# A change to a kernel

A Trainium2 kernel in Tile. Each change is traced through the code before it is run; then its result is given, and at the end why.

## The inputs

From the reference program:

~~~python
D_MODEL = 1024
BATCH = 1
SEQ = 2048
DEPTH = 1
PLE_DIM = 256
D_MIX = D_MODEL
W_GRP = D_MIX // 4
N_HEADS_GRP = 4
HEAD_DIM = W_GRP // N_HEADS_GRP
GMLP_CHUNK = 128
RGLRU_CONV = 4
RGLRU_C = 8.0
HGRN_CHUNK = 64
POOL_WINDOWS = (2, 4, 8, 16)
D_FF = 2816
FFN_CONV = 3
EPS = 1e-6
COLS_A = 2 * W_GRP
COLS_B = 2 * W_GRP
COLS_C = 4 * W_GRP
COLS_D = W_GRP
OFF_B = COLS_A
OFF_C = OFF_B + COLS_B
OFF_D = OFF_C + COLS_C
D_PROJ = OFF_D + COLS_D
kernel_name = "hymba_style_gmlp_rglru_hgrn2_pool_hybrid"
~~~

The reference program's inputs, by name, type and shape:

~~~text
x: float32 [1, 2048, 1024]
p: float32 [1, 1, 2048, 256]
norm1_g: float32 [1, 1024]
w_in: float32 [1, 1024, 2304]
a_ln_g: float32 [1, 256]
a_ln_b: float32 [1, 256]
a_ws: float32 [1, 4, 128, 128]
a_bs: float32 [1, 4, 128]
b_conv_w: float32 [1, 4, 256]
b_conv_b: float32 [1, 256]
b_wa: float32 [1, 4, 64, 64]
b_ba: float32 [1, 256]
b_wx: float32 [1, 4, 64, 64]
b_bx: float32 [1, 256]
b_lam: float32 [1, 256]
c_lb: float32 [1, 256]
c_norm_g: float32 [1, 64]
d_w: float32 [1, 4, 64, 64]
d_scale: float32 [1, 256]
w_out: float32 [1, 1024, 1024]
norm2_g: float32 [1, 1024]
w_up: float32 [1, 1024, 5632]
ffn_conv_w: float32 [1, 3, 5632]
ffn_conv_b: float32 [1, 5632]
w_down: float32 [1, 2816, 1024]
norm3_g: float32 [1, 1024]
w_pe: float32 [1, 256, 1024]
w_pg: float32 [1, 1024, 1024]
final_g: float32 [1024]
~~~

## The kernel

This version passes the check below. Parts that the changes do not touch are left out, as marked.

~~~python
import itertools
from contextlib import ExitStack
from types import SimpleNamespace
import numpy as np
import concourse.bass as bass
import concourse.tile as tile
from concourse import mybir
from concourse.masks import make_identity
from concourse._compat import with_exitstack
F32 = mybir.dt.float32
F32R = mybir.dt.float32r
BF16 = mybir.dt.bfloat16
# ... lines 13 to 16 left out
P = 128
D = 1024
KD = 8
C = 512
NT = 4
FF = 2816
NJ = FF // P
EPS = 1e-6
ZCOL = dict(f0=1280, f1=1408, q0=1024, q1=1152, xb0=512, xb1=640, d0=2048, d1=2176,
            gb0=768, gb1=896, g0=1792, g1=1920, u0=0, u1=128)
ZB = list(ZCOL)
W_Z = {n: i for i, n in enumerate(ZB)}
W_IV = 14
W_OUT = W_IV + 4
W_UP = W_OUT + 8
W_DN = W_UP + 2 * NJ
W_PG = W_DN + NJ
W_PE = W_PG + 8
W_ALL = W_PE + 2
CN = {}
_n = 0
for _name, _w in (("g1", 8), ("g2", 8), ("g3", 8), ("cw", 8), ("cb", 2), ("ba", 2), ("bx", 2), ("lam", 2),
                  ("clb", 2), ("cng", 1), ("ds", 2), ("lg", 2), ("lb", 2), ("fg", 8), ("fw", 132), ("fb", 44)):
    CN[_name] = _n
    _n += _w
NCOL = _n
NK = NJ // 2
AB11, AB12, AB22, AB21, AT2, AT1 = range(6)
DOWN = ("P1", "P6", "P7", "P5", "P3", "P4", "P2", "P2")
@with_exitstack
def trunk(ctx: ExitStack, tc: tile.TileContext, x, pT, wpk, cols, bd, wsT, bsr, masks, invd, out):
    nc = tc.nc
    V, S, G, T = nc.vector, nc.scalar, nc.gpsimd, nc.tensor
    NCH = x.shape[0]
    cst = ctx.enter_context(tc.tile_pool(name="cst", bufs=1))
    sm = ctx.enter_context(tc.tile_pool(name="sm", bufs=2))
    wp = ctx.enter_context(tc.tile_pool(name="wp", bufs=2))
    pm = ctx.enter_context(tc.tile_pool(name="pm", bufs=2, space=PSUM))
    pa = ctx.enter_context(tc.tile_pool(name="pa", bufs=4, space=PSUM))
    px = ctx.enter_context(tc.tile_pool(name="px", bufs=2, space=PSUM))
# ... lines 57 to 62 stand in the diff
    mhalf = cst.tile([P, 32], F32, tag="mhalf", name="mhalf")[:, :16]
    G.memset(mhalf, -0.5)
    ones = cst.tile([P, P], F32, tag="ones", name="ones")
    V.memset(ones, 1.0)
    onesr = cst.tile([P, P], F32R, tag="onesr", name="onesr")
    V.tensor_copy(onesr, ones)
    def cc(name, i=0, n=1):
        return col[:, CN[name] + i:CN[name] + i + n]
    ctx.enter_context(tc.manual_schedule(engines={nc.tensor.engine}))
    order = []
    for c in range(NCH):
        order += [W_Z[n] for n in ("f0", "f1", "q0", "q1")] + [W_IV + i for i in range(4)]
        order += [W_Z[n] for n in ("xb0", "xb1", "d0")]
# ... lines 76 to 81 stand in the diff
    for c in range(NCH):
        order += [W_PG + hf * 4 + kp for hf in range(2) for kp in range(4)]
    order = order[:-4]
    wq, wr, hks, NX = [], [], [], []
    wpos = [0, 0, 0]
    def w_new():
        return wp.tile([P, D], F32, tag="wr", name="wr", bufs=3)
    def w_raw(i, parts=1):
        raw = w_new()
        w = D // parts
        for n in range(parts):
            nc.sync.dma_start(raw[:, n * w:(n + 1) * w], wpk[i, :, n * w:(n + 1) * w])
        return raw
    def w_part(*src):
        raw = w_new()
        for n, (i, h) in enumerate(src):
            nc.sync.dma_start(raw[:, n * C:(n + 1) * C], wpk[i, :, h * C:(h + 1) * C])
        return raw
    def d_load(p, kk):
        r0, r1 = W_DN + 2 * kk, W_DN + 2 * kk + 1
        return dict(P1=lambda: [w_part((r0, 1))], P2=lambda: [w_part((r0, 0))], P4=lambda: [w_part((r1, 1))],
                    P5=lambda: [w_raw(r1)], P7=lambda: [w_part((r0, 1), (r1, 0))],
                    P6=lambda: [w_raw(r1), w_part((r0, 1))], P3=lambda: [w_raw(r1), w_raw(r0)])[p]()
    def d_left(p, t):
        a, a2 = t[0][:, :C], t[0][:, C:]
        if p in ("P5", "P6", "P3"):
            V.tensor_tensor(a, a, a2, op=ALU.add)
        if p == "P7":
            V.tensor_tensor(a, a, a2, op=ALU.subtract)
        if p == "P6":
            V.tensor_tensor(a, a, t[1][:, :C], op=ALU.subtract)
        if p == "P3":
            b = t[1][:, :C]
            V.tensor_tensor(b, b, t[1][:, C:], op=ALU.add)
            V.tensor_tensor(a, b, a, op=ALU.subtract)
        hi, lo = w_tile(name="wh")[:, :C], w_tile(name="wl")[:, :C]
        S.activation(hi, a, AF.Copy)
        V.tensor_tensor(lo, a, hi.bitcast(F32), op=ALU.subtract)
# ... lines 120 to 126 stand in the diff
        wpos[0] += 1
    def w_tile(dt=F32R, name="wh"):
        return wp.tile([P, D], dt, tag=name, name=name, bufs=4)
    def w_hl(raw, parts=1, eng=None):
        hi, lo = w_tile(name="wh"), w_tile(name="wl")
        w = D // parts
        for i in range(parts):
            S.activation(hi[:, i * w:(i + 1) * w], raw[:, i * w:(i + 1) * w], AF.Copy)
        for i in range(parts):
            sl = slice(i * w, (i + 1) * w)
            (eng or V).tensor_tensor(lo[:, sl], raw[:, sl], hi[:, sl].bitcast(F32), op=ALU.subtract)
        return hi, lo
    def w_up(g, v):
        H = D // 2
        a11, a12, a21, a22 = g[:, :H], g[:, H:], v[:, :H], v[:, H:]
        x1 = w_hl(g)
        sa = hks[1].tile([P, D], F32, tag="sw", name="sa", bufs=1)
        s2, s1 = sa[:, :H], sa[:, H:]
        V.tensor_tensor(s1, a21, a22, op=ALU.add)
        V.tensor_tensor(s2, s1, a11, op=ALU.subtract)
        x2 = w_hl(sa)
        V.tensor_tensor(s2, a12, s2, op=ALU.subtract)
        V.tensor_tensor(s1, a11, a21, op=ALU.subtract)
        hl = [hks[1].tile([P, H], F32R, tag=t, name=t, bufs=1) for t in ("w5h", "w5l")]
# ... lines 151 to 173 stand in the diff
    def w_ahead(eng=None):
        def ready():
            n = wpos[1]
            if n == len(order):
                return False
            u = is_up(n)
            return n < wpos[2] + (2 if u else 3) and (not u or len(hks) > 1)
        while ready():
            w_load_to(wpos[1] + 1)
            w_split(eng)
        n = wpos[1]
        w_load_to(n + (1 if is_up(n) else 2))
    def w_next(expect):
        w_ahead()
        return w_take(expect)
    def w_take(expect):
        wpos[2] += 1
        i, hi, lo = wq.pop(0)
        assert i == expect, (i, expect)
        return hi, lo
    def hkt(name):
        return hks[0].tile([P, C], F32R, tag="hk", name=name)
    def split(src, name, eng=None, mk=None):
        mk = mk or hkt
        hi = mk(name + "h")
        S.activation(hi, src, AF.Copy)
        lo = mk(name + "l")
        (eng or G).tensor_tensor(lo, src, hi.bitcast(F32), op=ALU.subtract)
        return hi, lo
    def block_k(ps, w, hT, k, terms=((1, 0), (0, 1), (0, 0))):
        ks = slice(k * P, (k + 1) * P)
        for i, (a, b) in enumerate(terms):
            T.matmul(ps, w[a][:, ks], hT[k][b], start=(k == 0 and i == 0), stop=(k == KD - 1 and i == 2))
    def block(wi, hT):
        wh, wl = w_next(wi)
        ps = pm.tile([P, C], F32, tag="mm", name="mm")
        for k in range(KD):
            block_k(ps, (wh, wl), hT, k)
        return ps
    def moving(acc, wi, act, first, last, tokens=False, ts=slice(0, C)):
        mul4(acc, w_next(wi), act, first, last, tokens, ts)
    def mul4(acc, w, act, first, last, tokens=False, ts=slice(0, C)):
        wh, wl = w
        for i in range(4):
            for k in range(2):
                ah, al = (a[:, ts] for a in act[k])
                f, l = first and k == 0, last and k == 1
                sl = slice(i * P, (i + 1) * P)
                if tokens:
                    wsl = slice(k * C, (k + 1) * C)
                    T.matmul(acc[i], al[:, sl], wh[:, wsl], start=f, stop=False)
                    T.matmul(acc[i], ah[:, sl], wl[:, wsl], start=False, stop=False)
                    T.matmul(acc[i], ah[:, sl], wh[:, wsl], start=False, stop=l)
                else:
                    wsl = slice(k * C + i * P, k * C + (i + 1) * P)
                    T.matmul(acc[i][:, ts], wl[:, wsl], ah, start=f, stop=False)
                    T.matmul(acc[i][:, ts], wh[:, wsl], al, start=False, stop=False)
                    T.matmul(acc[i][:, ts], wh[:, wsl], ah, start=False, stop=l)
    def acc4(n=NT):
        return [pa.tile([P, C], F32, tag="acc", name="acc") for _ in range(n)]
    def acc2():
        return [pm.tile([P, C], F32, tag="mm", name="mm") for _ in range(2)]
    banks = itertools.cycle((0, 0, 0, 0, 1, 1, 0, 0, 0, 0, 1, 1))
    def acc6():
        return [(pm.tile([P, C], F32, tag="mm", name="mm") if next(banks) else
                 pa.tile([P, C], F32, tag="acc", name="acc")) for _ in range(4)]
    def acc8():
        return acc2() + acc4() + [px.tile([P, C], F32, tag="mx", name="mx") for _ in range(2)]
    def n_new(nsum, rb, tmp, diag, hl=None):
        t = nsum()
        return SimpleNamespace(sum=t, sums=[t], hl=hl, hls=None, rbt=rb, tmp=tmp, diag=diag, n=0, rtag="rs", late=False)
    def n_sq(N, xb, pool=False):
        sq = N.tmp() if N.n else N.sum
        if pool:
            G.tensor_tensor(sq, xb, xb, op=ALU.mult)
# ... lines 249 to 253 left out
    def n_split(N, eng=None):
        N.hls = split(N.sum, "ns", eng, N.hl)
    def n_ss(N, whole=False, eng=None):
        nt = N.sums[0].shape[1] // P
        ps = px.tile([P, C], F32, tag="mx", name="mx")
        ms = sm.tile([P, 16], F32, tag="ms", name="ms")[:, :nt]
        if N.hls:
            for i, t in enumerate(N.hls):
                T.matmul(ps, onesr, t, start=(i == 0), stop=(i == 1))
            dg = N.tmp().rearrange("p (a b) -> p a b", a=nt)
            V.tensor_tensor(dg, ps.rearrange("p (a b) -> p a b", a=nt),
                            ident.unsqueeze(1).broadcast_to([P, nt, P]), op=ALU.mult)
            V.tensor_reduce(ms, dg, axis=mybir.AxisListType.X, op=ALU.add)
            V.tensor_scalar(ms, ms, 1.0 / D, EPS, op0=ALU.mult, op1=ALU.add)
        else:
            for i in range(nt):
                for t in N.sums:
                    T.matmul(ps[:, i:i + 1], t[:, i * P:(i + 1) * P], ones[:, 0:1], start=(t is N.sums[0]),
                             stop=(t is N.sums[-1]))
            V.tensor_scalar(ms, ps[:, :nt], 1.0 / D, EPS, op0=ALU.mult, op1=ALU.add)
        N.r = sm.tile([P, nt], F32, tag=N.rtag, name="rs", bufs=NCH if N.rtag == "rx" else 2)
        G.tensor_tensor(N.r, ms, mhalf[:, :nt], op=ALU.pow)
        if not N.late:
            n_diag(N, whole, eng)
    def n_diag(N, whole=False, eng=None, tag="r"):
# ... lines 279 to 291 left out
        V.tensor_tensor(rl, r, rh.bitcast(F32), op=ALU.subtract)
        N.d = [(onesr, diag(rh.bitcast(F32), V, F32R)), (onesr, diag(rl, eng or G, F32R))]
    def n_rb(N, psum=False):
        n = N.d[0][1].shape[1]
        ps = px.tile([P, C], F32, tag="mx", name="mx")[:, :n]
        for i, (o, d) in enumerate(N.d):
            T.matmul(ps, o, d, start=(i == 0), stop=(i == len(N.d) - 1))
        N.rb = ps
        if not psum:
            N.rb = N.rbt()[:, :n]
            S.activation(N.rb, ps, AF.Copy)
    def rb_pair(pr, rbp, nd):
        for i in range(2):
            N = NX[2 * pr + i]
            N.diag = nd
            N.rbt = lambda i=i: rbp[:, i]
            n_diag(N, False, V, "rx")
            n_rb(N)
        return rbp
    def n_gain(N, xb, gname, k):
        a = N.tmp()
        V.scalar_tensor_tensor(a, xb, cc(gname, k), N.rb, op0=ALU.mult, op1=ALU.mult)
        return a
    def n_out(N, xb, gname, k, hkt=None, eng=None):
        return split(n_gain(N, xb, gname, k), "hT", eng, hkt)
    def gained(ps, g, name):
        hi = hkt(name + "h")
        S.activation(hi, ps, AF.Identity, scale=g)
        lo = hkt(name + "l")
        V.scalar_tensor_tensor(lo, ps, g, hi.bitcast(F32), op0=ALU.mult, op1=ALU.subtract)
        return hi, lo
    with ExitStack() as st:
        hk = st.enter_context(tc.tile_pool(name="hk", bufs=28))
# ... lines 325 to 375 left out
        def n_new1(tag="qk"):
            sr = mt("s4", "nl", [P, 2, 16 + C])
            ta = mt("s2", "na", [P, 2, 16 + C])
            tb = mt(tag, "nb")
            tmp = itertools.cycle([ta[:, 0, :C], ta[:, 1, :C], tb[:, 0], tb[:, 1]])
            dg = iter([mt(f"kg{i}", "nd", [P, C], dt=F32R) for i in range(2)])
            hl = iter(())
            if tag == "qk":
                t = mt("xc", "ns", dt=F32R)
                hl = iter([t[:, 0], t[:, 1]])
            return n_new(lambda: sr[:, 0, :C], lambda: sr[:, 1, :C], lambda: next(tmp), lambda dt: next(dg),
                         lambda name: next(hl))
        def c_f(st, fb, ps=None):
# ... lines 389 to 397 left out
        def c_q(st, fb, ps=None):
# ... lines 399 to 474 left out
                ps = pa.tile([P, 2, 2, P], F32, tag="acc", name="acc")
# ... lines 476 to 482 left out
                pkv = pa.tile([P, 2, 2, P], F32, tag="acc", name="acc")
# ... lines 484 to 500 left out
                pso = pa.tile([P, 2, 2, P], F32, tag="acc", name="acc")
# ... lines 502 to 650 left out
                ps = pa.tile([P, C], F32, tag="acc", name="acc")
# ... lines 652 to 681 left out
        def d_in(st, fb):
# ... lines 683 to 696 left out
            lo, up = hs(0), hs(1)
# ... lines 698 to 714 left out
                ps = pa.tile([P, C], F32, tag="acc", name="acc")
                bdmm(ps, 4 + fb, st.ps[fb])
                st.mix[6 + fb] = gained(ps, cc("ds", fb), "mx")
        with tc.manual_schedule(engines={nc.vector.engine, nc.scalar.engine}):
# ... lines 719 to 732 left out
            psf = [pa.tile([P, C], F32, tag="acc", name="acc") for _ in range(2)]
# ... lines 734 to 762 left out
            def scaled(i, ps):
                zs[i] = half("zs")
                V.tensor_tensor(zs[i], ps, N.rb, op=ALU.mult)
# ... lines 766 to 770 left out
            psq.append(block(W_Z["q1"], u1))
# ... lines 772 to 774 left out
            h1 += [n_out(N, xs0[k], "g1", k, eng=V) for k in (2, 3)]
# ... lines 776 to 781 left out
            for h in range(4):
                G.affine_select(out=ws[:, h, :], in_=ws[:, h, :], pattern=[[1, P]], compare_op=ALU.is_ge, fill=0.0,
                                base=0, channel_multiplier=-1)
        bds = [c1.tile([P, 6 * P], F32R, tag=t, name=t) for t in ("bdh", "bdl")]
        S.activation(bds[0], bdr, AF.Copy)
        G.tensor_tensor(bds[1], bdr, bds[0].bitcast(F32), op=ALU.subtract)
        carry = SimpleNamespace(hb=halo_b, hprev=hprev, hd=halo_d)
        sidx = [0]
        for c in range(NCH):
            if c:
# ... lines 792 to 794 left out
                n_ss(NX[c - 1])
# ... lines 796 to 800 left out
            for i, blk in enumerate(blocks):
# ... lines 802 to 830 left out
            more = c + 1 < NCH
# ... lines 832 to 842 left out
            if not more:
                dg = itertools.cycle((0, 1))
                def rb0(i):
                    NX[i].diag = lambda dt: mt(f"kg{next(dg)}", "nd", [P, C], dt=dt)
                    n_diag(NX[i], False, V, "rx")
                    n_rb(NX[i], True)
                steps += [lambda: rb0(0), lambda: rb0(1)]
            if more:
                steps += [lambda: n_ss(N), lambda: n_rb(N)]
                steps += [lambda ks=ks: h1.extend([n_out(N, xs[k], "g1", k) for k in ks])
                          for ks in ((0, 1), (2, 3), (4, 5), (6,), (7,))]
            NX.append(n_new(lambda: sm.tile([P, C], F32, tag="xsum", name="xsum", bufs=1), None, lambda: half("xsq"), None))
            NX[c].rtag, NX[c].late = "rx", True
            for hf in range(2):
                acc = acc4() if hf == 0 else acc2() + acc4(2)
                for i, kp in enumerate((3, 1, 2, 0)):
                    moving(acc, W_OUT + hf * 4 + kp, st.mix[2 * kp:2 * kp + 2], kp == 3, kp == 0)
                    if steps:
                        steps.pop(0)()
                for i in range(4):
                    k = hf * 4 + i
                    xo = xp.tile([P, C], F32, tag="xo", name="xo", bufs=4)
                    nc.sync.dma_start(xo, x[c, :, k])
                    V.tensor_tensor(xo, xo, acc[i], op=ALU.add)
                    nc.sync.dma_start(x1d[c, :, k], xo)
                    n_sq(NX[c], xo)
    with ExitStack() as st:
        c2 = st.enter_context(tc.tile_pool(name="c2", bufs=1, reuse_waits="tile"))
        c3 = st.enter_context(tc.tile_pool(name="c3", bufs=1, reuse_waits="tile"))
        hks.append(c2)
        st.enter_context(tc.manual_schedule(engines={nc.sync.engine}))
        NP = NCH // 2
        hal = c3.tile([P, 2 * NJ, 2], F32, tag="hal", name="hal")
        G.memset(hal, 0.0)
        def At(name, shape=(P, 2, C), dt=F32):
            return c3.tile(list(shape), dt, tag="A", name=name, bufs=6)
        def Ht(name, shape=(P, 2, C), dt=F32):
            return c2.tile(list(shape), dt, tag="hx", name=name, bufs=28)
        def tt(name, dt=F32, tag="t", bufs=4):
            return c2.tile([P, C], dt, tag=tag, name=name, bufs=bufs)
        def gt(name, dt=F32):
            return tt(name, dt, "g", 8)
        def nd(dt):
            return tt("nd", dt)
        def n_new2():
            return n_new(lambda: gt("nsum"), lambda: gt("rb"), lambda: tt("nt"), nd, lambda name: tt(name, F32R))
        def hl2(src, mk, eng=None, name="h"):
            hi = mk(name + "h", dt=F32R)
            S.activation(hi, src, AF.Copy)
            lo = mk(name + "l", dt=F32R)
            (eng or V).tensor_tensor(lo, src, hi.bitcast(F32), op=ALU.subtract)
            return hi, lo
        def halves(hl):
            return [tuple(t[:, i] for t in hl) for i in range(2)]
        def load_p(c):
            raw = At("pr")
            nc.sync.dma_start(raw, pT[:, :, c * C:(c + 1) * C])
            hi, lo = [[gt("p", F32R) for _ in range(2)] for _ in range(2)]
            for k in range(2):
# ... lines 902 to 918 stand in the diff
        def h2_rows(pr, kb):
            rows = []
            for k in (kb, kb + 4):
                r = At("hr")
# ... lines 923 to 947 stand in the diff
            for kb in range(4):
                ks = slice(kb * P, (kb + 1) * P)
                for n, (a, b) in enumerate(((1, 0), (0, 1), (0, 0))):
                    T.matmul(ps, w[a][:, ks], h[kb][b], start=(first and kb == 0 and n == 0),
                             stop=(last and kb == 3 and n == 2), skip_group_check=True)
        def acc1():
            return pa.tile([P, C], F32, tag="acc", name="acc")
        t1s = {}
        def up_blocks(j, w, ops, pend, cg, cv, halo, lt, rt):
            a = pm.tile([P, C], F32, tag="mm", name="mm")
            prod(a, w["A11"], ops["B11"], True, False)
            halo(cg, 0, S.activation(cg[:, lt], a, AF.Copy))
            if pend:
                pend()
            b = acc1()
            prod(b, w["A12"], ops["B21"], True, True)
            V.tensor_tensor(cg[:, lt], cg[:, lt], b, op=ALU.add)
            prod(a, w["S2"], ops["T2"], False, False)
            S.activation(cg[:, rt], a, AF.Copy)
            e = acc1()
            prod(e, w["S1"], ops["T1"], True, False)
            prod(a, w["S3"], ops["T3"], False, True)
            halo(cv, 1, S.activation(cv[:, lt], a, AF.Copy))
            V.tensor_tensor(cv[:, rt], cv[:, lt], e, op=ALU.add)
            c = acc1()
# ... lines 973 to 980 stand in the diff
            cg, cv = rows
            lt, rt = slice(2, 2 + C), slice(2 + C, 2 + 2 * C)
            def halo(r, e, after):
                with tc.issue_after(after.ins):
                    S.activation(r[:, :2], hal[:, 2 * j + e], AF.Copy)
# ... lines 986 to 991 stand in the diff
                seven = ((a, "A11", "B11"), (b, "A12", "B21"), (f, "S4", "B22"), (c, "A22", "T4"), (a2, "S2", "T2"),
                         (e, "S1", "T1"), (a3, "S3", "T3"))
                for kb in range(4):
                    ks = slice(kb * P, (kb + 1) * P)
                    for ps, l, h in seven:
# ... lines 997 to 1002 stand in the diff
                V.tensor_tensor(cg[:, rt], cg[:, lt], a2, op=ALU.add)
                V.tensor_tensor(cv[:, lt], cg[:, rt], a3, op=ALU.add)
                V.tensor_tensor(cg[:, lt], cg[:, lt], b, op=ALU.add)
                V.tensor_tensor(cv[:, rt], cv[:, lt], e, op=ALU.add)
                V.tensor_tensor(cv[:, lt], cv[:, lt], c, op=ALU.add)
                V.tensor_tensor(cg[:, rt], cg[:, rt], e, op=ALU.add)
                V.tensor_tensor(cg[:, rt], cg[:, rt], f, op=ALU.add)
            else:
                a, e = up_blocks(j, w, ops, pend, cg, cv, halo, lt, rt)
            def conv(r, e):
                ch = j + e * NJ
                w0, w1, w2 = (cc("fw", t * 44 + ch) for t in range(3))
                if pr + 1 < NP:
                    G.tensor_copy(hal[:, 2 * j + e], r[:, 2 * C:])
                y = At("y", (P, 2 * C))
                S.activation(y, r[:, 2:], AF.Identity, bias=cc("fb", ch), scale=w2)
# ... lines 1019 to 1030 stand in the diff
                l, r = yg[:, :C], yg[:, C:]
                t = tt("ts")
                if j < NK:
                    V.tensor_tensor(t, r, l, op=ALU.subtract)
                    t1s[kk] = t
                    st = ((AB11, l), (AB12, r), (AT1, t))
                else:
                    V.tensor_tensor(t, r, t1s.pop(kk), op=ALU.subtract)
# ... lines 1039 to 1044 stand in the diff
            nc.sync.dma_start(t, x1d[X.c, :, 2 * i:2 * i + 2])
            X.xt.append(t)
            X.xs += [t[:, e] for e in range(2)]
        RIGHT = dict(P1=(AB11,), P2=(AB21,), P3=(AB22,), P4=(AB21, AT2), P5=(AT1,), P6=(AT2,), P7=(AB22, AB12))
        def d_right(p, kk, q=None):
            src = [At("ar") for _ in RIGHT[p]]
            for t, o in zip(src, RIGHT[p]):
                if q is None:
                    nc.sync.dma_start(t, actd[kk, :, o])
                else:
                    nc.sync.dma_start(t[:, 0], actd[kk, :, o, q])
            if q is None:
                if len(src) > 1:
                    V.tensor_tensor(src[0], src[0], src[1], op=ALU.subtract)
                return halves(hl2(src[0], Ht, V, "a"))
            t = Ht("a1", dt=F32R)
            S.activation(t[:, 0], src[0][:, 0], AF.Copy)
            V.tensor_tensor(t[:, 1], src[0][:, 0], t[:, 0].bitcast(F32), op=ALU.subtract)
            return [(t[:, 0], t[:, 1])]
        def d_prod(p, accs, qs, first, last, sides=()):
            sides = list(sides)
            for kk in range(NK):
                cur = ahead.pop(0)
                d_ahead()
                w = w_next((p, kk))
                for n, q in enumerate(qs):
                    for i in range(4):
                        for m, (a, b) in enumerate(((1, 0), (0, 1), (0, 0))):
# ... lines 1073 to 1080 left out
        def d_ahead():
            while len(ahead) < 3:
                e = next(rights, None)
                if e is None:
                    break
                ahead.append(d_right(*e))
        def add(X, k, ps):
            V.tensor_tensor(X.xs[k], X.xs[k], ps, op=ALU.add)
        def down(Xs):
# ... lines 1090 to 1092 left out
            def acc():
# ... lines 1094 to 1100 left out
            a = acc()
# ... lines 1102 to 1108 left out
            a = acc()
# ... lines 1110 to 1113 left out
            a = acc()
# ... lines 1115 to 1118 left out
            side = [lambda: None, lambda: n_ss(Xs[1].N), lambda: None, lambda: n_rb(Xs[1].N), lambda: None,
                    lambda: n_ss(Xs[3].N), lambda: None, lambda: n_rb(Xs[3].N)]
# ... lines 1121 to 1133 left out
        def h3_piece(X, kp, mk=At):
            a = At("h3")
            for e in range(2):
                V.scalar_tensor_tensor(a[:, e], X.xs[2 * kp + e], cc("g3", 2 * kp + e), X.N.rb, op0=ALU.mult, op1=ALU.mult)
            return halves(hl2(a, mk, name="h3"))
# ... lines 1139 to 1142 left out
        def load_pe(X, k):
            t = At("pl")
            for e in range(2):
                nc.sync.dma_start(t[:, e], ppd[X.c, k + e])
            return t
        pieces = iter([(c, kp) for c in (1, 3, 0, 2) for kp in range(4)])
        def h3_next():
            e = next(pieces, None)
            if e is not None:
                Xs[e[0]].h3.append(h3_piece(Xs[e[0]], e[1], Ht))
        def gates(X, mh, sides):
            pl = [load_pe(X, mh * 4), load_pe(X, mh * 4 + 2)]
            acc = acc6()
            for kp in range(4):
                moving(acc, W_PG + mh * 4 + kp, X.h3[kp], kp == 0, kp == 3)
# ... lines 1158 to 1161 left out
            for i in range(4):
                k = mh * 4 + i
                t = tt("tg")
                S.activation(t, acc[i], AF.Tanh, scale=0.5)
                gate(X.xs[k], t, pl[i // 2][:, i % 2], lambda xv: n_sq(X.NF, xv))
        outs = []
        def fin(X, N, ks, ts=slice(0, C), later=False):
            for k in ks:
                for e in range(2):
                    xv = X.xt[k][:, e, ts]
                    V.scalar_tensor_tensor(xv, xv, cc("fg", 2 * k + e), N.rb, op0=ALU.mult, op1=ALU.mult)
                outs.append((out[X.c, :, 2 * k:2 * k + 2, ts], X.xt[k][:, :, ts]))
            if not later:
                fin_out()
        def fin_out():
            while outs:
                nc.sync.dma_start(*outs.pop(0))
        js = [j + e * NK for j in range(NK) for e in range(2)]
        nothing = lambda: None
        def get_p(pr, i):
            pts[2 * pr + i] = load_p(2 * pr + i)
        pts = {}
        rows = h2_rows(0, 0)
# ... lines 1185 to 1214 stand in the diff
        down(Xs)
        P0 = None
        for c in (1, 3, 0):
            X = Xs[c]
            X.NF = n_new2()
            s0 = [nothing, nothing, nothing, lambda P0=P0: n_ss(P0.NF)] if P0 else []
            s1 = [nothing, lambda P0=P0: n_rb(P0.NF), lambda P0=P0: fin(P0, P0.NF, range(4), later=True)] if P0 else []
            if c == 1:
                s0 = [lambda: sums(2, range(4)), lambda: n_ss(Xs[0].N), lambda: sums(2, range(4, 8)), lambda: n_rb(Xs[0].N)]
                s1 = [lambda: n_split(Xs[2].N, V), nothing, lambda: n_ss(Xs[2].N), nothing]
            if c == 3:
                s0[0] = lambda: n_rb(Xs[2].N)
            if c == 0:
                s0[1] = fin_out
            gates(X, 0, s0)
            gates(X, 1, s1)
            n_split(X.NF, V)
            P0 = X
# ... lines 1233 to 1235 left out
        def w_stay(i):
            raw = w_raw(W_PG + 4 + i)
            wt.extend(halves(hl2(raw.rearrange("p (a b) -> p a b", a=2), Ht, V, "wt")))
        s0 = [lambda: w_stay(0), lambda: w_stay(1), lambda: (w_stay(2), w_stay(3), fin_out()), lambda: n_ss(P0.NF)]
# ... lines 1240 to 1247 left out
        acc = acc2() + acc4(2)
        for ti in range(2):
            ts = slice(ti * 256, ti * 256 + 256)
            sums = [NF.sum[:, ts]]
            NT_ = SimpleNamespace(sums=sums, hls=None, rbt=NF.rbt, diag=NF.diag, rtag="rs", late=False)
            def sq(xv):
                t = NF.tmp()[:, ts]
                S.activation(t, xv, AF.Square)
                if ti and i == 3:
                    sums.append(t)
                else:
                    V.tensor_tensor(sums[0], sums[0], t, op=ALU.add)
            for i in range(4):
                for k in range(KD):
                    sl = slice(i * P, (i + 1) * P)
                    for j, (a, b) in enumerate(((1, 0), (0, 1), (0, 0))):
                        T.matmul(acc[i][:, ts], wt[k][a][:, sl], h3[k][b][:, ts], start=(k == 0 and j == 0),
                                 stop=(k == KD - 1 and j == 2))
                t = tt("tg")[:, ts]
                S.activation(t, acc[i][:, ts], AF.Tanh, scale=0.5)
                gate(X.xs[4 + i][:, ts], t, pe[i][:, ts], sq)
                if ti and i == 0:
                    n_ss(N0)
                if ti and i == 1:
                    n_rb(N0)
                    fin(X, N0, range(2), slice(0, 256))
                if ti and i == 2:
                    fin(X, N0, range(2, 4), slice(0, 256))
# ... lines 1276 to 1278 left out
        n_ss(N, True)
        n_rb(N, True)
        fin(X, N, range(4), ts)
def layout(x, p, norm1_g, w_in, a_ln_g, a_ln_b, a_ws, a_bs, b_conv_w, b_conv_b, b_wa, b_ba, b_wx, b_bx, b_lam, c_lb,
           c_norm_g, d_w, d_scale, w_out, norm2_g, w_up, ffn_conv_w, ffn_conv_b, w_down, norm3_g, w_pe, w_pg, final_g):
    A = lambda t: np.asarray(t)
    x = A(x)[0]
    SEQ = x.shape[0]
    w_in, w_out, w_up, w_down, w_pe, w_pg = (A(t)[0] for t in (w_in, w_out, w_up, w_down, w_pe, w_pg))
    def blk(w, c0):
        return w.reshape(KD, P, -1)[:, :, c0:c0 + P].transpose(1, 0, 2).reshape(P, D)
    def mov(w, kp, c0):
        return w.reshape(-1, P, w.shape[1])[2 * kp:2 * kp + 2, :, c0:c0 + C].transpose(1, 0, 2).reshape(P, D)
# ... lines 1292 to 1294 left out
    t += [mov(w_out, kp, hf * C) for hf in range(2) for kp in range(4)]
    t += [blk(w_up, j * P + e * FF) for j in range(NJ) for e in range(2)]
    dn = w_down.reshape(NJ, P, 2, C)
# ... lines 1298 to 1300 left out
    t += [mov(w_pg, kp, hf * C) for hf in range(2) for kp in range(4)]
    t += [mov(w_pe, 0, hf * C) for hf in range(2)]
# ... lines 1303 to 1310 left out
    for i, w in enumerate((b_wa, b_wx, d_w)):
# ... lines 1312 to 1324 left out
    for g, w in enumerate((2, 4, 8, 16)):
# ... lines 1326 to 1328 left out
    r = dict(x=xT, pT=pT, wpk=wpk, cols=cols, bd=bd, wsT=wsT, bsr=bsr,
# ... lines 1330 to 1332 left out
def kernel(**inputs):
# ... lines 1334 to 1338 left out
    for name in _INS:
        a = lay[name]
        arrays[f"in_{name}_dram"] = a
        args.append(nc.dram_tensor(f"in_{name}_dram", a.shape, mybir.dt.from_np(a.dtype), kind="ExternalInput").ap())
# ... lines 1343 to 1348 left out
    return np.ascontiguousarray(res.transpose(0, 3, 2, 1)).reshape(1, shape[0] * C, D)
~~~

## The check

Each version is built for the chip and then run in the instruction-level simulator with its race detector on. The run must end, and the outputs must be finite and agree with the reference within bounds. A version can fail by a data race, a semaphore race, a deadlock, NaN or inf, wrong values, a read of memory that it has not written, or a refusal by the build. The simulator fills memory that was never written with NaN and refuses most reads of bytes that still belong to an earlier tile. Tile gives a tile its slot at its first write; tiles of one tag take their slots in the order in which the code first writes them, while other ready work may be reordered; a deadlock over slots is found when the kernel is built.

## Change 1, to the kernel above

~~~diff
--- before.py
+++ after.py
@@ -57,6 +57,9 @@
     x1d = tc.dram_tile([NCH, P, KD, C], F32, name="x1d")
     actd = tc.dram_tile([NK, P, 6, NCH // 2, C], F32, name="actd")
     ppd = tc.dram_tile([NCH, KD, P, C], F32, name="ppd")
+    wsd = tc.dram_tile([W_UP + 2, 2, P, D], F32, name="wsd")
+    usd = tc.dram_tile([6, P, D], F32, name="usd")
+    u5d = tc.dram_tile([2, P, D // 2], F32, name="u5d")
     col = cst.tile([P, 256], F32, tag="col", name="col")[:, :NCOL]
     ident = cst.tile([P, P], F32, tag="ident", name="ident")
     make_identity(nc, ident)
@@ -76,6 +79,10 @@
         order += [W_Z[n] for n in (("d1", "gb0") if c else ("gb0", "d1"))]
         order += [W_Z[n] for n in ("gb1", "g0", "g1", "u0", "u1")]
         order += [W_OUT + hf * 4 + kp for hf in range(2) for kp in (3, 1, 2, 0)]
+    w_stores = []
+    kept = {i: i for i in range(W_UP)}
+    kept.update({W_PE + i: W_UP + i for i in range(2)})
+    kept["u", 0] = None
     for pr in range(NCH // 2):
         order += [W_PE, W_PE + 1] + [("u", j + e * NK) for j in range(NK) for e in range(2)]
     order += [(p, kk) for p in DOWN for kk in range(NK)]
@@ -120,7 +127,9 @@
         return hi, lo
     def w_load(parts=1):
         e = order[wpos[0]]
-        if isinstance(e, tuple):
+        if e in kept and e in order[:wpos[0]]:
+            wr.append(None)
+        elif isinstance(e, tuple):
             wr.append([w_raw(W_UP + 2 * e[1] + i) for i in range(2)] if e[0] == "u" else d_load(*e))
         else:
             wr.append(w_raw(e, parts))
@@ -151,23 +160,53 @@
         S.activation(hl[0], a22, AF.Copy)
         V.tensor_tensor(hl[1], a22, hl[0].bitcast(F32), op=ALU.subtract)
         x3 = w_hl(sa)
-        def part(x, i):
-            return tuple(t[:, i * H:(i + 1) * H] for t in x)
-        return dict(A11=part(x1, 0), A12=part(x1, 1), S2=part(x2, 0), S1=part(x2, 1), S4=part(x3, 0),
-                    S3=part(x3, 1), A22=tuple(hl))
+        return x1, x2, x3, hl
     def is_up(n):
         return n < len(order) and isinstance(order[n], tuple) and order[n][0] == "u"
+    def u_parts(x1, x2, x3, w5):
+        def part(x, i):
+            return tuple(t[:, i * (D // 2):(i + 1) * (D // 2)] for t in x)
+        return dict(A11=part(x1, 0), A12=part(x1, 1), S2=part(x2, 0), S1=part(x2, 1), S4=part(x3, 0),
+                    S3=part(x3, 1), A22=tuple(w5))
     def w_split(eng=None, parts=1):
         raw = wr.pop(0)
         n = wpos[1]
-        if is_up(n):
-            wq.append((order[n], w_up(*raw), None))
-        elif isinstance(order[n], tuple):
-            wq.append((order[n],) + d_left(order[n][0], raw))
+        e = order[n]
+        if raw is None:
+            if is_up(n):
+                x = [(w_tile(name="wh"), w_tile(name="wl")) for _ in range(3)]
+                w5 = [hks[1].tile([P, D // 2], F32R, tag=t, name=t, bufs=1) for t in ("w5h", "w5l")]
+                for i, t in enumerate(x[0] + x[1] + x[2]):
+                    nc.sync.dma_start(t.bitcast(F32), usd[i])
+                for i, t in enumerate(w5):
+                    nc.sync.dma_start(t.bitcast(F32), u5d[i])
+                wq.append((e, u_parts(*x, w5), None))
+            else:
+                hl = w_tile(name="wh"), w_tile(name="wl")
+                for i, t in enumerate(hl):
+                    nc.sync.dma_start(t.bitcast(F32), wsd[kept[e], i])
+                wq.append((e,) + hl)
+        elif is_up(n):
+            *x, w5 = w_up(*raw)
+            if e in kept:
+                for i, t in enumerate(x[0] + x[1] + x[2]):
+                    w_stores.append((usd[i], t.bitcast(F32)))
+                for i, t in enumerate(w5):
+                    w_stores.append((u5d[i], t.bitcast(F32)))
+            wq.append((e, u_parts(*x, w5), None))
+        elif isinstance(e, tuple):
+            wq.append((e,) + d_left(e[0], raw))
         else:
-            eng = eng or (V if (order[n] >= W_IV or n < 16) and n != 5 else G)
-            wq.append((order[n],) + w_hl(raw, parts, eng))
+            eng = eng or (V if (e >= W_IV or n < 16) and n != 5 else G)
+            hl = w_hl(raw, parts, eng)
+            if e in kept:
+                for i, t in enumerate(hl):
+                    nc.sync.dma_start(wsd[kept[e], i], t.bitcast(F32))
+            wq.append((e,) + hl)
         wpos[1] += 1
+    def w_one():
+        w_load_to(wpos[1] + 1)
+        w_split()
     def w_load_to(n):
         while wpos[0] < len(order) and wpos[0] < n:
             w_load()
@@ -902,17 +941,19 @@
                 S.activation(hi[k], raw[:, k], AF.Copy)
                 V.tensor_tensor(lo[k], raw[:, k], hi[k].bitcast(F32), op=ALU.subtract)
             return list(zip(hi, lo))
-        def pe_products(pr, pts, stores):
-            for hf in range(2):
-                w = w_next(W_PE + hf)
-                for e in range(2):
-                    c = 2 * pr + e
-                    acc = acc6()
-                    mul4(acc, w, pts[e], True, True)
-                    for i in range(4):
-                        t = tt("pe")
-                        S.activation(t, acc[i], AF.Copy)
-                        stores.append((ppd[c, hf * 4 + i], t))
+        def pe_products(c, hf, w, stores=None):
+            acc = acc6()
+            mul4(acc, w, pts[c], True, True)
+            def out(n):
+                for i in n:
+                    t = tt("pe")
+                    S.activation(t, acc[i], AF.Copy)
+                    st = (ppd[c, hf * 4 + i], t)
+                    if stores is None:
+                        nc.sync.dma_start(*st)
+                    else:
+                        stores.append(st)
+            return out
         def flush(stores):
             for _ in range(4):
                 nc.sync.dma_start(*stores.pop(0))
@@ -923,25 +964,27 @@
                 nc.sync.dma_start(r, x1d[2 * pr:2 * pr + 2, :, k].rearrange("c p t -> p c t"))
                 rows.append(r)
             return rows
-        def h2_kb(rows, kb, rbp, ops):
+        def h2_kb(rows, kb, rbp, ops, part=(0, 1)):
             b1, b2 = rows
-            for r, k in zip(rows, (kb, kb + 4)):
-                for o, rb in rbp:
-                    V.scalar_tensor_tensor(r[:, o], r[:, o], cc("g2", k), rb, op0=ALU.mult, op1=ALU.mult)
-            b11 = Ht("b11", dt=F32R)
-            S.activation(b11[:, 0], b1[:, 0], AF.Copy)
-            V.tensor_tensor(b11[:, 1], b1[:, 0], b11[:, 0].bitcast(F32), op=ALU.subtract)
-            ops["B11"].append((b11[:, 0], b11[:, 1]))
-            for n, o in zip(("B21", "B22"), halves(hl2(b2, Ht, V, "b2"))):
-                ops[n].append(o)
-            V.tensor_tensor(b1[:, 0], b1[:, 1], b1[:, 0], op=ALU.subtract)
-            V.tensor_tensor(b1[:, 1], b2[:, 1], b1[:, 1], op=ALU.subtract)
-            V.tensor_tensor(b2[:, 1], b2[:, 1], b1[:, 0], op=ALU.subtract)
-            V.tensor_tensor(b2[:, 0], b2[:, 0], b2[:, 1], op=ALU.subtract)
-            for n, o in zip(("T4", "T2"), halves(hl2(b2, Ht, V, "tb"))):
-                ops[n].append(o)
-            for n, o in zip(("T1", "T3"), halves(hl2(b1, Ht, V, "ta"))):
-                ops[n].append(o)
+            if 0 in part:
+                for r, k in zip(rows, (kb, kb + 4)):
+                    for o, rb in rbp:
+                        V.scalar_tensor_tensor(r[:, o], r[:, o], cc("g2", k), rb, op0=ALU.mult, op1=ALU.mult)
+                b11 = Ht("b11", dt=F32R)
+                S.activation(b11[:, 0], b1[:, 0], AF.Copy)
+                V.tensor_tensor(b11[:, 1], b1[:, 0], b11[:, 0].bitcast(F32), op=ALU.subtract)
+                ops["B11"].append((b11[:, 0], b11[:, 1]))
+                for n, o in zip(("B21", "B22"), halves(hl2(b2, Ht, V, "b2"))):
+                    ops[n].append(o)
+            if 1 in part:
+                V.tensor_tensor(b1[:, 0], b1[:, 1], b1[:, 0], op=ALU.subtract)
+                V.tensor_tensor(b1[:, 1], b2[:, 1], b1[:, 1], op=ALU.subtract)
+                V.tensor_tensor(b2[:, 1], b2[:, 1], b1[:, 0], op=ALU.subtract)
+                V.tensor_tensor(b2[:, 0], b2[:, 0], b2[:, 1], op=ALU.subtract)
+                for n, o in zip(("T4", "T2"), halves(hl2(b2, Ht, V, "tb"))):
+                    ops[n].append(o)
+                for n, o in zip(("T1", "T3"), halves(hl2(b1, Ht, V, "ta"))):
+                    ops[n].append(o)
         def new_ops():
             return {n: [] for n in ("B11", "B21", "B22", "T1", "T2", "T3", "T4")}
         def prod(ps, w, h, first, last):
@@ -973,8 +1016,8 @@
             prod(c, w["A22"], ops["T4"], True, True)
             V.tensor_tensor(cv[:, lt], cv[:, lt], c, op=ALU.add)
             return a, e
-        def up(pr, j, ops, pend, by_k=False):
-            w = w_next(("u", j))[0]
+        def up(pr, j, ops, pend, by_k=False, hook=()):
+            w = (w_take if hook else w_next)(("u", j))[0]
             rows = []
             for e in range(2):
                 rows.append(At("cr", (P, 2 + 2 * C)))
@@ -986,6 +1029,8 @@
             if by_k:
                 if pend:
                     pend()
+                if hook:
+                    hook[0]()
                 a, a2 = acc2()
                 b, e, c, f = acc4()
                 a3 = px.tile([P, C], F32, tag="mx", name="mx")
@@ -997,6 +1042,8 @@
                         for n, (i, o) in enumerate(((1, 0), (0, 1), (0, 0))):
                             T.matmul(ps, w[l][i][:, ks], ops[h][kb][o], start=(kb == 0 and n == 0),
                                      stop=(kb == 3 and n == 2), skip_group_check=True)
+                if hook:
+                    hook[1]()
                 cp = S.activation(cg[:, lt], a, AF.Copy)
                 halo(cg, 0, cp)
                 halo(cv, 1, cp)
@@ -1019,12 +1066,7 @@
                 V.scalar_tensor_tensor(y, r[:, 1:1 + 2 * C], w1, y, op0=ALU.mult, op1=ALU.add)
                 V.scalar_tensor_tensor(y, r[:, 0:2 * C], w0, y, op0=ALU.mult, op1=ALU.add)
                 return y
-            yv = conv(cv, 1)
-            def finish():
-                if not by_k:
-                    prod(e, w["S4"], ops["B22"], False, True)
-                    V.tensor_tensor(cg[:, rt], cg[:, rt], e, op=ALU.add)
-                yg = conv(cg, 0)
+            def act(yg, yv):
                 S.activation(yg, yg, AF.Gelu_apprx_tanh)
                 V.tensor_tensor(yg, yg, yv, op=ALU.mult)
                 kk = j % NK
@@ -1039,6 +1081,18 @@
                     st = ((AB21, l), (AB22, r), (AT2, t))
                 for o, v in st:
                     nc.sync.dma_start(actd[kk, :, o, pr], v)
+            if hook:
+                def conv2():
+                    yv = conv(cv, 1)
+                    yg = conv(cg, 0)
+                    return lambda: act(yg, yv)
+                return conv2
+            yv = conv(cv, 1)
+            def finish():
+                if not by_k:
+                    prod(e, w["S4"], ops["B22"], False, True)
+                    V.tensor_tensor(cg[:, rt], cg[:, rt], e, op=ALU.add)
+                act(conv(cg, 0), yv)
             return finish
         def load_x(X, i):
             t = Ht("x2")
@@ -1185,30 +1239,60 @@
         rbp = [(e, NX[e].rb) for e in range(2)]
         for i in range(2):
             get_p(0, i)
-        for pr in range(NP):
-            ops, stores = new_ops(), []
-            rows = [rows, h2_rows(pr, 1)]
-            if pr:
-                pend()
-            pend = None
-            pe_products(pr, [pts[2 * pr + i] for i in range(2)], stores)
-            for kb in range(4):
-                if kb < 2:
-                    rows.append(h2_rows(pr, kb + 2))
-                h2_kb(rows[kb], kb, rbp, ops)
-                flush(stores)
-            for n, j in enumerate(js):
-                pend = up(pr, j, ops, pend, n == 0 or (pr + 1 < NP and n == NJ - 1))
-                if pr == 0 and n == 2:
-                    n_ss(NX[NCH - 1])
-                if pr + 1 < NP:
-                    if n == 16:
-                        r = c2.tile([P, 2, C], F32, tag="rbp", name="rbp", bufs=1)
-                        rbp = [(slice(0, 2), rb_pair(pr + 1, r, nd))]
-                    if n in (18, 20):
-                        get_p(pr + 1, (n - 18) // 2)
-            if pr + 1 < NP:
-                rows = h2_rows(pr + 1, 0)
+        ops, stores, pend = new_ops(), [], None
+        rows = [rows, h2_rows(0, 1)]
+        for hf in range(2):
+            w = w_next(W_PE + hf)
+            for c in range(2):
+                pe_products(c, hf, w, stores)(range(4))
+        for kb in range(4):
+            if kb < 2:
+                rows.append(h2_rows(0, kb + 2))
+            h2_kb(rows[kb], kb, rbp, ops)
+            flush(stores)
+        for st in w_stores:
+            nc.sync.dma_start(*st)
+        for n, j in enumerate(js[:-1]):
+            pend = up(0, j, ops, pend, n == 0)
+            if n == 2:
+                n_ss(NX[NCH - 1])
+            if n == 16:
+                r = c2.tile([P, 2, C], F32, tag="rbp", name="rbp", bufs=1)
+                rbp = [(slice(0, 2), rb_pair(1, r, nd))]
+            if n in (18, 20):
+                get_p(1, (n - 18) // 2)
+        with tc.manual_schedule(engines={nc.vector.engine, nc.scalar.engine}):
+            ops2, rows = new_ops(), []
+            def before():
+                rows.append(h2_rows(1, 0))
+                w_one()
+            def after():
+                h2_kb(rows[0], 0, rbp, ops2)
+                rows.append(h2_rows(1, 1))
+            conv2 = up(0, js[-1], ops, pend, True, (before, after))
+            w_one()
+            w = w_take(W_PE)
+            pe_products(2, 0, w)(range(4))
+            ev = pe_products(3, 0, w)
+            act = conv2()
+            ev(range(2))
+            act()
+            ev(range(2, 4))
+            w_one()
+            w_load()
+            w = w_take(W_PE + 1)
+            pe_products(2, 1, w)(range(4))
+            h2_kb(rows[1], 1, rbp, ops2, (0,))
+            ev = pe_products(3, 1, w)
+            ev(range(2))
+            h2_kb(rows[1], 1, rbp, ops2, (1,))
+            ev(range(2, 4))
+            for kb in (2, 3):
+                rows.append(h2_rows(1, kb))
+                h2_kb(rows[kb], kb, rbp, ops2)
+        pend = None
+        for n, j in enumerate(js):
+            pend = up(1, j, ops2, pend, n == 0)
         d_ahead()
         pend()
         Xs = [SimpleNamespace(c=c, xt=[], xs=[], h3=[], N=n_new2()) for c in range(NCH)]
~~~

### Trace

1. Hunks, in order.
 - DRAM tiles `wsd`, `usd`, `u5d` are added.
 - `kept` and `w_stores` are added beside `order`.
 - `w_load` appends `None` for a repeated kept entry.
 - `w_up` returns its raw tiles, and `u_parts` slices them.
 - `w_split` gains a reload path (sync DMA into tags `wh`, `wl`, `w5h`, `w5l`) and store paths. `w_one` loads one entry and splits one.
 - `pe_products` becomes one chunk and one half, with its evictions (tag `t`) deferred.
 - `h2_kb` takes `part`.
 - `up` takes `hook`, using `w_take` in place of `w_next`. It calls hook 0 before and hook 1 after the by-k matmuls, and returns `conv2`.
 - The `pr` loop is unrolled. The seam between the pairs runs inside `tc.manual_schedule(engines={nc.vector.engine, nc.scalar.engine})`.

2. DRAM indices. `kept` maps 0..W_UP-1 to themselves and the two W_PE entries to W_UP and W_UP+1; `wsd` has W_UP+2 rows, so these fit. The `W_PG` entries lie above W_UP and are not kept. `usd` holds 6 tiles [P, D], matching x1, x2, x3 as hi/lo pairs; `u5d` holds 2 of half width. Shapes agree.

3. Is each row written before it is reloaded? `e in order[:wpos[0]]` holds only for a second or later occurrence, and splits follow order, so the first split has emitted the `wsd` stores. For ("u", 0), call the first W_PE index b. `w_next(W_PE+1)` runs with wpos[2] = b+1, and u0 at b+2 satisfies n < b+3, so it is split and queues 8 entries. `for st in w_stores` emits them before the first `up`. The read comes 22 ups later, and Tile tracks the dependence. This closes.

4. Reload dtypes. `t.bitcast(F32)` on both sides means no DMA cast, which the Trainium skill restricts to GpSimd's queue. The bits were already rounded when stored, so the values are the same.

5. Position counters at the seam. Let p be the second W_PE's index: js[21] is at p-1 and js[20] at p-2. The loop `for n, j in enumerate(js[:-1])` ends with `w_next(("u", js[20]))`, where wpos[2] = p-2.
 - n = p-1 is an up: p-1 < p, so js[21] is split.
 - n = p is W_PE, not an up: `n < wpos[2] + (2 if u else 3)` reads p < p+1, so W_PE is split here too.
 - n = p+1: p+1 < p+1 is false. `w_load_to(n + 2)` then brings wpos[0] to p+3, adding `None` for W_PE+1 and for u0.
 So the manual block starts with wpos[1] = p+1.

6. The three `w_one` calls. The first, in `before`, splits p+1 (W_PE+1). The second, after `up`, splits p+2 (the reloaded u0). The third, after `ev(range(2, 4))`, calls `w_load_to(p+4)`, which loads p+3 = ("u", js[1]) = ("u", 11). That key is not in `kept`, so it is raw, and the call splits it with `w_up`. The takes run js[21], W_PE, W_PE+1, u0, so the assertions in `w_take` hold.

7. Slots of `wh` (bufs=4) up to the second call. js[21] holds 3 and W_PE holds 1. W_PE+1 takes a js[21] slot after the by-k matmuls. u0 takes the other two js[21] slots, then W_PE's slot, which frees when `pe_products(3, 0, w)` has done its matmuls. Sync is in code order, so it holds there. Can that stop the PE? The first product's `ppd` stores sit behind it on sync. Its evictions write tag `t` (bufs=4), one slot of which is held by `t1s[10]` until `act()`. Three evictions go through. Counting only the printed `acc6` calls, the first four leave the cycle at 16 mod 12 = 4, so this product uses pm, pm, pa, pa and the next uses pa, pa, pm, pm. The two pm banks come from evictions 0 and 1, and the two pa banks from js[21]'s own. Product (3, 0) can finish, u0 loads, the stores drain and eviction 3 proceeds. This is tight but closes.

8. Tag `A` (bufs=6). First writes run hr(1,0) x2, hr(1,1) x2, cg, cv, yv, yg. The first hr pair is freed by `h2_kb(rows[0], 0, ...)`, which V and S run before `conv2()`, so yv and yg fit. Rows 2 and 3 follow cg, cv and then yv, yg. This closes.

9. Tag `hx` (bufs=28). Seven tiles per kb times four fills it. kb = 0 of the new pair needs the old kb = 0 tiles, freed because the by-k loop has kb outermost and `after` follows all those matmuls. None of those matmuls waits on the new pair's `h2_kb`. This closes.

10. Does the third `w_one` find its slots? All four `wh` slots then hold W_PE+1 and u0's x1, x2, x3. `w_up` for ("u", 11) needs three more, each first written by `S.activation(hi[...], raw[...], AF.Copy)` in `w_hl`, on S, whose order is manual here.
 - Its x1 needs W_PE+1 to be released, that is, after the matmuls of both `pe_products(2, 1, w)` and `pe_products(3, 1, w)`.
 - Its x2 needs a u0 tile to be released. u0 is read only by `up(1, 0, ...)`, emitted after the manual block.

11. Can `up(1, 0)` run while S waits? Its matmuls read `ops2` for kb = 0..3. kb = 1, 2, 3 are produced by `h2_kb(rows[1], 1, ...)` and the `for kb in (2, 3)` loop, whose `S.activation` copies come later in S's code order than `w_up`. So the split of u1 waits for u0's matmuls, those matmuls wait for h2 pieces, and those pieces wait behind the split on S. The cycle is closed whatever the bank rotation.

12. x1 closes a cycle sooner. Under step 7's bank count, `pe_products(2, 1)` takes pa x4 and `pe_products(3, 1)` takes pm, pm, pa, pa. The last two pa banks need the evictions of (2, 1), which are S instructions behind the blocked copy. That stalls before x2 is reached.

13. Could reordering escape it? The block names the vector and scalar engines as manual, and the PE and sync are manual already. Tiles of one tag are also first written in code order. In the ordinary loop, splitting u1 before u0's matmuls is harmless because V and S are free to run other ready work; here they are not. The remaining `w_load()` would ask for a fourth `wr` slot of 3, and only waits on the same split.

14. Weighing. Indices, stored rows, dtypes and take order hold. The certain fault on every schedule is the third `w_one`: it splits one entry further than the four `wh` slots allow inside an in-order V/S block. The forecast is a slot deadlock, found when the kernel is built.

Verdict before the run: it deadlocks (chance of passing: 7 in 100).

### Result

The version deadlocked.

~~~text
DeadlockException: Deadlock detected!
Tile acc_9734 (needed by I-9748, InstMatmult from kernel.py::268) is waiting for a slot of tag 'acc' (without tag= or offset=, a tile's tag is its name) of pool 'pa' (bufs=4); all of that tag's slots are held by acc_9683, acc_9684, acc_9685, acc_9686.
Tile wh_9658 (needed by I-9660, InstActivation from kernel.py::143) is waiting for a slot of tag 'wh' (without tag= or offset=, a tile's tag is its name) of pool 'wp' (bufs=4); all of that tag's slots are held by wh_9411, wh_9541, wh_9543, wh_9545.
Tile wr_9681 (needed by I-9682, InstDMACopy from kernel.py::100) is waiting for a slot of tag 'wr' (without tag= or offset=, a tile's tag is its name) of pool 'wp' (bufs=3); all of that tag's slots are held by wr_9654, wr_9656, wr_9679.
If the tiles on a line above must be live at the same time, raise bufs= for their tag or give some of them another tag.
  line 1429, in kernel: with tile.TileContext(nc) as tc:
~~~

## Why change 1 failed

Another version passed the same check. Against the failing version:

~~~diff
--- before.py
+++ after.py
@@ -79,7 +79,7 @@
         order += [W_Z[n] for n in (("d1", "gb0") if c else ("gb0", "d1"))]
         order += [W_Z[n] for n in ("gb1", "g0", "g1", "u0", "u1")]
         order += [W_OUT + hf * 4 + kp for hf in range(2) for kp in (3, 1, 2, 0)]
-    w_stores = []
+    w_stores, w_hold = [], []
     kept = {i: i for i in range(W_UP)}
     kept.update({W_PE + i: W_UP + i for i in range(2)})
     kept["u", 0] = None
@@ -213,7 +213,7 @@
     def w_ahead(eng=None):
         def ready():
             n = wpos[1]
-            if n == len(order):
+            if n == len(order) or n in w_hold:
                 return False
             u = is_up(n)
             return n < wpos[2] + (2 if u else 3) and (not u or len(hks) > 1)
@@ -1252,6 +1252,7 @@
             flush(stores)
         for st in w_stores:
             nc.sync.dma_start(*st)
+        w_hold.append(wpos[2] + NJ)
         for n, j in enumerate(js[:-1]):
             pend = up(0, j, ops, pend, n == 0)
             if n == 2:
@@ -1269,6 +1270,7 @@
             def after():
                 h2_kb(rows[0], 0, rbp, ops2)
                 rows.append(h2_rows(1, 1))
+            w_hold.clear()
             conv2 = up(0, js[-1], ops, pend, True, (before, after))
             w_one()
             w = w_take(W_PE)
~~~

`w_ahead` is the cause. When `w_next` for js[20] runs, `wpos[2]` is p-2, with p the index of the second `W_PE`. The test `n < wpos[2] + (2 if u else 3)` therefore lets entry p be split as well, and the manual block starts with `wpos[1]` = p+1. Its three `w_one()` calls then split p+1, p+2 and p+3, two entries past the block's last take, p+1.

The third call runs `w_up` on ("u", 11). Its first `S.activation(hi...)` needs a fifth `wh` tile while `W_PE + 1` and reloaded ("u", 0) hold four: wh_9411, wh_9541, wh_9543 and wh_9545, likely in that order.

`W_PE + 1` frees only after `pe_products(3, 1, w)`. That product lacks an `acc` bank, because the four belong to `pe_products(2, 1, w)`, whose evictions stand behind the blocked copy on the in-order scalar engine. The `wr` line follows: `w_load()` asks for a fourth raw tile of three.

The repair's `w_hold.append(wpos[2] + NJ)` holds entry p, since `wpos[2]` is then p-22. `n in w_hold` stops the early split and `w_hold.clear()` lifts the hold. The calls then split p, p+1 and p+2, which is a cure. Slot allocation in the code and the message decide the case.

On a chip. The build stops while the instructions are being ordered, so no program exists and nothing reaches a chip.

The trace in hindsight. Steps 5, 6, 10 and 12 decided it: the one-entry lead, the `wh` count and the `acc` cycle. No step in it fails. Recounted: `wpos[1]` = p+1 at the block's start, p+3 = ("u", 11), seven `hx` tiles times four = 28, and 16 mod 12 = 4 for the `acc6` cycle. Step 12's cycle is the one reported, with all four `acc` slots held and a matmul waiting for a fifth. Step 11's longer cycle through `ops2` is not reached in the message. Step 7 rested on the printed `acc6` calls alone; the four consecutive `acc` holders fit its count. Step 13's fourth `wr` tile of three also appears. The message settles step 7's tight wait: the three `wh` holders numbered two apart are the reloaded ("u", 0)'s, and `pe_products(2, 1, w)` already holds its banks. The passing version splits `W_PE` later, so that wait does not arise there in the same form; it settles steps 8 and 9 as buildable.

To carry over. When a lookahead loop is replaced by explicit load-and-split calls inside a block scheduled in code order, carry the lookahead's counters across the seam and count slots for each explicit call. A split one entry early can block the evictions that would free its own slot.
